# A change to a kernel

A Trainium2 kernel in Tile. Each change is traced through the code before it is run; then its result is given, and at the end why.

## The inputs

From the reference program:

~~~python
D_MODEL = 1024
BATCH = 1
SEQ = 512
DEPTH = 1
PLE_DIM = 256
CHUNK = 128
A_GROUPS = 8
A_GROUP_DIM = D_MODEL // A_GROUPS
A_WIDTH = A_GROUPS * A_GROUP_DIM
B_HEADS = 8
B_QK_DIM = 64
B_V_DIM = 2 * B_QK_DIM
B_QK_WIDTH = B_HEADS * 2 * B_QK_DIM
B_WIDTH = B_HEADS * B_V_DIM
Q_BLOCK = 128
ROPE_THETA = 10000.0
LN_EPS = 1e-5
RMS_EPS = 1e-5
DEEPNORM_ALPHA = (2 * DEPTH) ** 0.25
DEEPNORM_BETA = (8 * DEPTH) ** -0.25
IN_SIZES = (A_WIDTH, A_WIDTH, A_WIDTH, B_QK_WIDTH, B_QK_WIDTH, B_WIDTH, B_WIDTH, D_MODEL, D_MODEL)
IN_WIDTH = sum(IN_SIZES)
IN_OFFSETS = tuple(int(o) for o in np.cumsum(IN_SIZES)[:-1])
B_V_OFFSET = 3 * A_WIDTH + 2 * B_QK_WIDTH
kernel_name = "hybrid_gmlp_diffattn_gated_deepnorm"
_drawn_inputs = setup_inputs
def setup_inputs(seed: int = 0) -> dict:
    key = jax.random.key(seed)
    ks = jax.random.split(key, 24)
    f32 = jnp.float32
    nrm = lambda k, shape, scale: jax.random.normal(k, shape, f32) * scale
    x = nrm(ks[0], (BATCH, SEQ, D_MODEL), 1.0)
    p = nrm(ks[1], (DEPTH, BATCH, SEQ, PLE_DIM), 1.0)
    offset = jax.random.randint(ks[2], (BATCH, 1), 0, 1024, dtype=jnp.int32)
    positions = offset + jnp.arange(SEQ, dtype=jnp.int32)[None, :]
    w_in = nrm(ks[3], (DEPTH, D_MODEL, IN_WIDTH), D_MODEL ** -0.5)
    w_in = w_in.at[:, :, B_V_OFFSET:B_V_OFFSET + B_WIDTH].multiply(DEEPNORM_BETA)
    a_ln_g = 1.0 + nrm(ks[4], (DEPTH, A_WIDTH), 0.05)
    a_ln_b = nrm(ks[5], (DEPTH, A_WIDTH), 0.02)
    a_w_s = nrm(ks[6], (DEPTH, A_GROUPS, CHUNK, CHUNK), CHUNK ** -0.5)
    a_b_s = 1.0 + nrm(ks[7], (DEPTH, A_GROUPS, CHUNK), 0.1)
    b_lam_q1 = nrm(ks[8], (DEPTH, B_QK_DIM), 0.1)
    b_lam_k1 = nrm(ks[9], (DEPTH, B_QK_DIM), 0.1)
    b_lam_q2 = nrm(ks[10], (DEPTH, B_QK_DIM), 0.1)
    b_lam_k2 = nrm(ks[11], (DEPTH, B_QK_DIM), 0.1)
    b_subln_g = 1.0 + nrm(ks[12], (DEPTH, B_V_DIM), 0.05)
    w_branch_a = nrm(ks[13], (DEPTH, A_WIDTH, D_MODEL), A_WIDTH ** -0.5 * DEEPNORM_BETA)
    w_branch_b = nrm(ks[14], (DEPTH, B_WIDTH, D_MODEL), B_WIDTH ** -0.5 * DEEPNORM_BETA)
    w_out = nrm(ks[15], (DEPTH, D_MODEL, D_MODEL), D_MODEL ** -0.5 * DEEPNORM_BETA)
    w_ple = nrm(ks[16], (DEPTH, PLE_DIM, D_MODEL), PLE_DIM ** -0.5 * DEEPNORM_BETA)
    w_ple_gate = nrm(ks[17], (DEPTH, D_MODEL, D_MODEL), D_MODEL ** -0.5)
    ln_g = 1.0 + nrm(ks[18], (DEPTH, D_MODEL), 0.05)
    ln_b = nrm(ks[19], (DEPTH, D_MODEL), 0.02)
    return {"x": x, "p": p, "positions": positions, "w_in": w_in,
            "a_ln_g": a_ln_g, "a_ln_b": a_ln_b, "a_w_s": a_w_s, "a_b_s": a_b_s,
            "b_lam_q1": b_lam_q1, "b_lam_k1": b_lam_k1, "b_lam_q2": b_lam_q2, "b_lam_k2": b_lam_k2,
            "b_subln_g": b_subln_g, "w_branch_a": w_branch_a, "w_branch_b": w_branch_b,
            "w_out": w_out, "w_ple": w_ple, "w_ple_gate": w_ple_gate,
            "ln_g": ln_g, "ln_b": ln_b}
def setup_inputs(seed=0):
    import zlib
    import numpy as np
    out = dict(_drawn_inputs(seed))
    spreads = {}
    factors = {'a_ln_g': 36.242,
     'a_ln_b': 64.0,
     'a_b_s': 8.0,
     'b_lam_q1': 7.441,
     'b_lam_k1': 24.402,
     'b_lam_q2': 38.399,
     'b_lam_k2': 12.436,
     'b_subln_g': 21.502,
     'ln_b': 2.847}
    for name, (base, spread) in spreads.items():
        noise = np.random.default_rng([zlib.crc32(name.encode()), seed]).standard_normal(out[name].shape)
        drawn = base * np.exp(spread * noise) if base else spread * noise
        out[name] = __import__('jax').numpy.asarray(drawn.astype(out[name].dtype))
    for name, factor in factors.items():
        out[name] = (out[name] * factor).astype(out[name].dtype)
    return out
~~~

## The kernel

This version passes the check below. Parts that the changes do not touch are left out, as marked.

~~~python
import heapq
import math
from contextlib import ExitStack
import numpy as np
import concourse.bass as bass
import concourse.tile as tile
from concourse import mybir
from concourse._compat import with_exitstack
from concourse.masks import make_identity
F32 = mybir.dt.float32
F32R = mybir.dt.float32r
BF16 = mybir.dt.bfloat16
I32 = mybir.dt.int32
AF = mybir.ActivationFunctionType
OP = mybir.AluOpType
AX = mybir.AxisListType
P = 128
D = 1024
T = 512
KT = D // P
NT = T // P
NH = 8
DK = 64
HALF = DK // 2
PLE = 256
ALPHA = 2.0 ** 0.25
LAM_INIT = 0.2
EPS = 1e-5
BIG = 1e30
WARM = 9
GATE = 6
ASK = 14
# ... lines 33 to 39 stand in the diff
COMBINE = (10, 10, 13, 11)
TURN = (23, 24, 32, 27)
VALUES = (34, 36, 41, 41)
TAIL = (2, 14, 26, 44)
# ... lines 44 to 62 stand in the diff
RESIDUE = (30, 18)
def two_pi_parts():
    rest, parts = 2.0 * math.pi, []
    for bits in (5, 1, 7, 7):
        e = math.floor(math.log2(rest)) - bits + 1
        q = math.floor(rest / 2.0 ** e) * 2.0 ** e
        parts.append(q)
        rest -= q
    parts.append(float(np.float32(rest)))
    return parts
def feature_units(off, n):
    return [("f", [off + g * P + c for c in range(P)]) for g in range(n)]
# ... lines 75 to 86 stand in the diff
UA, VA, ZA, QO, KO, VO, ZB, GA, GB = (i * D for i in range(9))
QUARTERS = {"11": (0, 1), "21": (2, 3), "12": (4, 5), "22": (6, 7)}
CHAINS = (("a", "11"), ("c", "21"), ("a", "12"), ("b", "22"), ("a", "22"), ("b", "12"), ("a", "21"))
READY = ("11", "21", 0, "22", 1, 2, 3)
MAKING = ((0, "begin", "11"), (2, "begin", "22"), (0, "add", "12"), (2, "add", "12"),
          (1, "begin", 0), (1, "add", "22"), (3, "begin", 1), (3, "add", "21"))
def plan():
    units, steps, made_of = [], [], {}
    def add(name, w, us):
        for u in us:
            steps.append((name, len(units), "", None))
            units.append((w, u))
    def quad(name, w, us):
        first, last = len(units), {}
        units.extend((w, u) for u in us)
        for chain, quarter in CHAINS:
            for j in range(2):
                steps.append((name, first + QUARTERS[quarter][j], chain, last.get((chain, j))))
                last[chain, j] = len(steps) - 1
    def ready_quad(name, w, us):
        first = len(units)
        units.extend((w, u) for u in us)
        for what in READY:
            for j in range(2):
                unit = ("sum", what, j) if isinstance(what, int) else first + QUARTERS[what][j]
                steps.append((name, unit, "xy"[j], None))
        for q, us in QUARTERS.items():
            made_of[q] = [first + u for u in us]
# ... lines 115 to 126 stand in the diff
    quad("gb", "in", token_units(GB))
    quad("pg", "pg", token_units(0))
    add("ple", "ple", [("p", 1), ("p", 0)])
    ready_quad("wb", "b", token_units(0))
    add("wa", "a", token_units(0))
    add("out", "out", token_units(0))
    return units, steps, made_of
UNITS, STEPS, MADE_OF = plan()
FOLLOWS = {step[3]: i for i, step in enumerate(STEPS) if step[3] is not None}
def pack(ws):
    out = np.empty((len(UNITS), P, 1024), np.float32)
    for i, (w, u) in enumerate(UNITS):
        a = ws[w]
        if u[0] == "f":
            cols = u[1]
            if cols[-1] - cols[0] == P - 1:
                s = a[:, cols[0]:cols[0] + P]
            else:
                s = a[:, cols]
            out[i] = s.reshape(KT, P, P).transpose(1, 0, 2).reshape(P, 1024)
# ... lines 147 to 155 left out
def bcast(ap, n, parts=P):
    return bass.AP(tensor=ap.tensor, offset=ap.offset, ap=[[0, parts], [1, n]])
@with_exitstack
def hybrid_layer(ctx: ExitStack, tc: tile.TileContext, a, out: bass.AP):
    nc = tc.nc
    pe, dve, act, pool, sp = nc.tensor, nc.vector, nc.scalar, nc.gpsimd, nc.sync
    ctx.enter_context(tc.manual_schedule())
    consts = ctx.enter_context(tc.tile_pool(name="consts", bufs=1))
    wraw = ctx.enter_context(tc.tile_pool(name="wraw", bufs=3))
    wsp = ctx.enter_context(tc.tile_pool(name="wsp", bufs=4))
    big = ctx.enter_context(tc.tile_pool(name="big", bufs=1))
    psum = ctx.enter_context(tc.tile_pool(name="psum", bufs=1, space=bass.MemoryType.PSUM))
    dram = ctx.enter_context(tc.tile_pool(name="dram", bufs=1, space=bass.MemoryType.DRAM))
    def pbank(tag, bufs):
        return psum.tile([P, T], F32, tag=tag, name=f"ps_{tag}", bufs=bufs)
    def pp():
        return pbank("pp", 3)
    def main_banks():
        return [pp(), pp(), pp(), pbank("tx", 1)]
# ... lines 175 to 178 left out
    def later(n, fn, *args):
        clock[1] += 1
        heapq.heappush(agenda, (clock[0] + n, clock[1], fn, args))
# ... lines 182 to 191 left out
    def three(ps, s_h, s_l, m_h, m_l, first, last, read_within=False):
        product(ps, s_h, m_h, first, False, read_within)
# ... lines 194 to 198 left out
    def cut(h, l, x, alone=False):
        if alone:
            dve.tensor_copy(h, x)
        else:
            act.activation(h, x, AF.Copy)
        dve.tensor_tensor(out=l, in0=x, in1=h.bitcast(F32), op=OP.subtract)
    sums = []
    wsd = dram.tile([4, 2, P, 1024], F32, name="wsd")
    def weights(unit):
        return W[unit] if isinstance(unit, int) else wsd[unit[1], unit[2]]
    def make_sums(at):
        def step(n, what, of, j):
            source = weights(("sum", of, j) if isinstance(of, int) else MADE_OF[of][j])
            if what == "add":
                pool.dma_start(out=wsd[n, j], in_=source, accum_op=OP.add, max_dma_last_dim=4096)
            else:
                sp.dma_start(out=wsd[n, j], in_=source)
        for i, (n, what, of) in enumerate(MAKING):
            for j in range(2):
                later(at[i] + 12 * j, step, n, what, of, j)
    def load(u, pieces=1, first=sp):
# ... lines 220 to 228 left out
        n = 1024 // pieces
        raw[u] = r
        for j in range(pieces):
            queue = sp if j else first
            queue.dma_start(out=r[:, j * n:(j + 1) * n], in_=weights(unit)[:, j * n:(j + 1) * n])
            yield
    def follow(u):
        if u in FOLLOWS:
            raw[FOLLOWS[u]] = raw[u]
            pool.dma_start(out=raw[u], in_=W[STEPS[FOLLOWS[u]][1]], accum_op=OP.add)
# ... lines 239 to 243 left out
    def prep(u, pieces=1):
        if u < len(STEPS) and u not in split:
            run(load(u))
            h, l = parts_of(u)
            n = 1024 // pieces
            for j in range(pieces):
# ... lines 250 to 253 left out
    def spread(u, high=HIGH[0], low=LOW[0]):
# ... lines 255 to 257 left out
        def high_part():
            act.activation(h, raw[u], AF.Copy)
        def low_part():
            dve.tensor_tensor(out=l, in0=raw[u], in1=h.bitcast(F32), op=OP.subtract)
# ... lines 262 to 264 left out
    def next_unit(name):
# ... lines 266 to 273 left out
        return split.pop(u)
    def next_pair(name, i):
# ... lines 276 to 282 left out
        def ask(at, v, fits=lambda chain: True):
            if v < len(STEPS) and fits(STEPS[v][2]):
                later(at, lambda: run(load(v)))
        for v in range(u + 4, u + 8):
            ask(1, v, lambda chain: chain in ("x", "y"))
        within = [bool(v < len(STEPS) and STEPS[v][2]) for v in range(u, u + 6)]
        ask(1 if within[2] else 20, u + 6)
        ask(9, u + 5, lambda chain: chain != "b" and chain != "c")
        ask(12, u + 7, lambda chain: chain != "a" and (chain or within[4]))
        for j, at in enumerate(SPLITS.get(name, SPLITS[""])):
            spread(u + 2 + j, *(BEHIND if i == 5 and j and name != "wb" else at))
        return split.pop(u), split.pop(u + 1)
# ... lines 295 to 297 left out
    def feature_group(ps, name, mh, ml):
        h, l = next_unit(name)
        for k in range(KT):
            s = slice(k * P, (k + 1) * P)
            three(ps, h[:, s], l[:, s], mh[:, k, :], ml[:, k, :], k == 0, k == KT - 1)
    def token_chunk(banks, name, sh, sl):
        for k in range(KT):
# ... lines 305 to 307 left out
            for t in range(NT):
                ts = slice(t * P, (t + 1) * P)
                three(banks[t], sh[:, k, ts], sl[:, k, ts], h[:, m], l[:, m], k == 0, k == KT - 1)
    zeros = big.tile([P, T], BF16, name="zeros", tag="Y")
# ... lines 312 to 315 left out
    xh = big.tile([P, KT, T], F32R, name="xh", tag="X0")
    xl = big.tile([P, KT, T], F32R, name="xl", tag="X1")
    xr = big.tile([P, KT, T], F32, name="xr", tag="U")
    arrive = [load(u, 2, sp if u else act) for u in range(3)]
    next(arrive[0])
    for k in range(KT):
        sp.dma_start(out=xr[:, k, :], in_=a["xT"][k * P:(k + 1) * P, :])
# ... lines 323 to 328 left out
    pool.affine_select(out=mask[:, T - P:], in_=mask[:, T - P:], compare_op=OP.is_ge, fill=-BIG,
                       base=0, pattern=[[-1, P]], channel_multiplier=1)
# ... lines 331 to 338 left out
    lamv = consts.tile([P, 4, DK], F32, name="lamv")
    def load_constants():
        sp.dma_start(out=g08, in_=a["subln_g"].rearrange("a p -> p a"))
        for i, n in enumerate(("q1", "k1", "q2", "k2")):
            sp.dma_start(out=lamv[:, i, :], in_=bcast(a["lam_" + n], DK))
    attn = ExitStack()
    ap_ = attn.enter_context(tc.tile_pool(name="attn", bufs=1))
    v = ap_.tile([P, NT, D], F32, name="v")
    def small(shape, name, bufs=6):
        return consts.tile(shape, F32, name=name, tag=name, bufs=bufs)
    def rope_tables():
        pos = ap_.tile([P, P], I32, name="pos", tag="m", bufs=6)
        ang = ap_.tile([P, P], F32, name="ang", tag="m", bufs=6)
        n = ap_.tile([P, P], F32, name="nn", tag="m", bufs=6)
        made = [ap_.tile([P, P], F32, name="made", tag="m", bufs=6) for _ in range(2)]
        spread_out = dram.tile([2, P, P], F32, name="tables")
        magic = 1.5 * 2.0 ** 23
        near = float(np.float32(2 * math.pi))
        def ask_positions():
            pool.dma_start(out=invf, in_=a["invf"])
            for c in range(NT):
                pool.dma_start(out=pos[c * HALF:(c + 1) * HALF, :],
                             in_=bcast(a["pos"][:, c * P:(c + 1) * P], P, HALF))
# ... lines 362 to 364 left out
        def reduce(parts):
            dve.tensor_scalar(out=n, in0=ang, scalar1=1.0 / (2 * math.pi), scalar2=magic,
                              op0=OP.mult, op1=OP.add)
            dve.tensor_scalar(out=n, in0=n, scalar1=magic, scalar2=None, op0=OP.subtract)
            for c in parts:
                dve.scalar_tensor_tensor(out=ang, in0=n, scalar=-c, in1=ang, op0=OP.mult, op1=OP.add)
        def sines():
            pi32 = float(np.float32(math.pi))
            dve.tensor_scalar(out=ang, in0=ang, scalar1=pi32, scalar2=-pi32, op0=OP.min, op1=OP.max)
            dve.scalar_tensor_tensor(out=n, in0=ang, scalar=-1.0, in1=ang, op0=OP.mult, op1=OP.max)
            act.activation(made[0], ang, AF.Sin)
            act.activation(made[1], n, AF.Sin, bias=halfpi[:, 0:1], scale=-1.0)
        def put():
            for i, t in enumerate(made):
                act.dma_start(out=spread_out[i], in_=t)
# ... lines 380 to 386 stand in the diff
        angles()
        reduce(two_pi_parts())
        yield
        reduce((near, float(np.float32(2 * math.pi - near))))
        sines()
        later(TABLES[0], put)
        later(TABLES[1], get)
        yield
    tables = rope_tables()
    next(tables)
    cuts = [prep(u, 2) for u in range(3)]
    for k in range(KT):
        cut(xh[:, k, :], xl[:, k, :], xr[:, k, :], k == 0)
# ... lines 400 to 406 left out
    def lam_dots():
        junk = small([P, DK], "junk", 1)
        for i in range(2):
            dve.tensor_tensor(out=junk, in0=lamv[:, 2 * i, :], in1=lamv[:, 2 * i + 1, :], op=OP.mult)
            dve.tensor_reduce(out=lamd[:, i:i + 1], in_=junk, axis=AX.X, op=OP.add)
# ... lines 412 to 414 left out
    def lam():
        dve.tensor_tensor(out=neglam, in0=lame[:, 1:2], in1=lame[:, 0:1], op=OP.subtract)
        dve.tensor_scalar(out=neglam, in0=neglam, scalar1=-LAM_INIT, scalar2=None, op0=OP.add)
    tmp = []
    def pairs(turn):
        one, two = [pp(), pp()], [pp(), pbank("tx", 1)]
        return (one, two)[not turn], (one, two)[turn], [pbank("sc", 2) for _ in range(2)]
    def of_parts(h, l, k0, t0):
        def at(t, k):
            ts = slice(t0 + t * P, t0 + (t + 1) * P)
            return h[:, k0 + k, ts], l[:, k0 + k, ts]
        return at
    def of_sum(parts, c):
        def at(t, k):
            ts = slice(t * P, (t + 1) * P)
            return parts[0][:, c, k, ts], parts[1][:, c, k, ts]
        return at
    def operands(h, l, parts):
        s1, s2, n4, s3 = parts if callable(parts[0]) else [of_sum(parts, c) for c in range(4)]
        return (of_parts(h, l, 0, 0), of_parts(h, l, 4, 0), s1, n4, s2, s3, of_parts(h, l, 4, 2 * P))
    def quad(name, left, banks, place, done, last=None):
        X, Y, Z = banks
        kept = {}
        def keep(key, bank):
            kept[key] = tmp[0](key[0])
            act.activation(kept[key], bank, AF.Copy)
        def block(c, t, first, second, op, spare):
            z = place(c, t)
            z = spare if z is None else z
            dve.tensor_tensor(out=z, in0=first, in1=second, op=op)
# ... lines 445 to 447 left out
        def after2(t):
            s1 = kept.pop(("s1", t))
            block(0, t, X[t], s1, OP.add, s1)
# ... lines 451 to 455 left out
        def block_of_6(t):
            s2 = kept.pop(("s2", t))
            block(1, t, Z[t], s2, OP.subtract, s2)
        def after7(t):
            s5 = kept.pop(("s5", t))
            block(1, 2 + t, s5, Y[t], OP.subtract, s5)
        def after4(t):
            z = place(0, 2 + t)
            done(0, 2 + t, tmp[0]("z") if z is None else z, Y[t])
        steps = ((Y, True, after1), (X, True, after2), (Z, True, after5), (Z, False, None),
                 (Y, False, after6), (Y, False, after7), (Y, False, after4))
        for i, (bank, first, after) in enumerate(steps):
            w = next_pair(name, i)
            if i == 6 and last:
                last()
            for t in range(2):
                for k in range(4):
                    h, l = w[k // 2]
                    m = slice((k % 2) * T, (k % 2 + 1) * T)
# ... lines 475 to 481 stand in the diff
        def quarter(k, t):
            return source[:, k:k + 2, t * 2 * P:(t + 1) * 2 * P]
        def piece(kp, j):
            x11, x12 = quarter(2 * kp, 0), quarter(4 + 2 * kp, 0)
            x21, x22 = quarter(2 * kp, 1), quarter(4 + 2 * kp, 1)
            op, x, y = ((OP.subtract, x21, x22), (OP.subtract, made.get(0), x11),
                        (OP.add, made.get(1), x12), (OP.subtract, x11, x21))[j]
            m, h, l = (tile_of(i, j, kp) for i in range(3))
            made[j] = m
            dve.tensor_tensor(out=m, in0=x, in1=y, op=op)
            def store(i, part):
                act.dma_start(out=store_to[i, 2 * j + kp],
                              in_=part.rearrange("p a b -> p (a b)").bitcast(F32))
            def high():
                act.activation(h, m, AF.Copy)
                store(0, h)
            def low():
                dve.tensor_tensor(out=l, in0=m, in1=h.bitcast(F32), op=OP.subtract)
                later(5, store, 1, l)
            later(steps[0], high)
            later(steps[1], low)
# ... lines 503 to 509 stand in the diff
            m.append(ap_.tile([P, T], F32, name="m", tag="m", bufs=6))
            dve.tensor_tensor(out=m[-1], in0=bank, in1=table, op=OP.mult)
        def join():
# ... lines 513 to 547 stand in the diff
                feature_group(bank, name, xh, xl)
            later(at[2 * i], turn, bank, cs)
# ... lines 550 to 556 stand in the diff
        def out_of():
            for i, bank in enumerate(banks):
                act.activation(yb[0][:, 2 * p + i, :], bank, AF.Silu)
        later(at, out_of)
    def attention(p, begin, stretch=1.0):
        todo = {}
        def scores(h, i):
            n = (i + 1) * P
            q, k0, k1 = stacks["q", h], stacks["k", h], stacks["kx", h]
            sc = [pbank("sc", 2) for _ in range(2)]
            for m in range(2):
                for o, kk in enumerate((k0, k1)):
# ... lines 569 to 575 stand in the diff
                                         accum_out=st[:, m:m + 1])
                if m == 0:
                    dve.tensor_scalar(out=st[:, 0:1], in0=st[:, 0:1], scalar1=-math.log(T),
                                      scalar2=None, op0=OP.add)
                act.activation(pr[m][:, :n], pr[m][:, :n], AF.Exp, bias=st[:, m:m + 1], scale=-1.0,
                               accum_out=st[:, 2 + m:3 + m])
            todo[h, i] = pr, st
# ... lines 583 to 596 stand in the diff
        def transposes(h, i):
            n = (i + 1) * P
            ad = todo[h, i]
            tr = pbank("tr", 1)
            for j in range(i + 1):
                pe.transpose(tr[:, j * P:(j + 1) * P], ad[:, j * P:(j + 1) * P], ident)
            at = ap_.tile([P, T], F32, name="at", tag="at", bufs=2)
            act.activation(at[:, :n], tr[:, :n], AF.Copy)
            todo[h, i] = at
        def values(h, i):
            at = todo.pop((h, i))
            if i == 0:
                todo["po", h] = pbank("po", 1)
            po = todo["po", h]
            for j in range(i + 1):
                pe.matmul(po[:, i * P:(i + 1) * P], at[:, j * P:(j + 1) * P],
# ... lines 613 to 619 stand in the diff
            dve.tensor_scalar(out=on, in0=on, scalar1=2.0 ** 64, scalar2=-2.0 ** 64, op0=OP.min, op1=OP.max)
            sq = ap_.tile([P, NT, P], F32, name="sq", tag="at", bufs=2)
            act.activation(sq, on, AF.Square, scale=2.0 ** -8)
            todo["sq", h] = on, sq
        def norm(h):
            on, sq = todo["sq", h]
            ss = small([P, NT], "ss", 2)
            f = small([P, NT], "f", 2)
            ok = small([P, NT], "ok", 2)
            dve.tensor_reduce(out=ss, in_=sq, axis=AX.X, op=OP.add)
            dve.tensor_scalar(out=ok, in0=ss, scalar1=2.0 ** 112, scalar2=None, op0=OP.is_lt)
            dve.tensor_scalar(out=ss, in0=ss, scalar1=2.0 ** 112, scalar2=2.0 ** 16 / P,
                              op0=OP.min, op1=OP.mult)
            dve.tensor_scalar(out=ss, in0=ss, scalar1=EPS, scalar2=None, op0=OP.add)
            pool.tensor_tensor(out=f, in0=ss, in1=mhalf[:, :NT], op=OP.pow)
            pool.tensor_tensor(out=f, in0=f, in1=ok, op=OP.mult)
            todo["f", h] = f
        def scale(h):
            on, _ = todo["sq", h]
            f = todo.pop(("f", h))
            pool.tensor_tensor(out=on, in0=on, in1=f[:, :, None].to_broadcast([P, NT, P]), op=OP.mult)
        def turned(h):
            on, _ = todo.pop(("sq", h))
            tr = pbank("tx" if h < NH - 1 else "tr", 1)
            for i in range(NT):
# ... lines 645 to 647 left out
        at = begin
        for hd in range(2):
            h = 2 * p + hd
            for i in range(NT):
                n = round(at)
# ... lines 653 to 656 left out
                at += PERIOD[i] * stretch
            n += VALUES[NT - 1]
            for d, fn in zip(TAIL, (squares, norm, scale, turned)):
                later(n + d, fn, h)
    later(LAMBDAS[0], load_constants)
    for n, fn in zip(LAMBDAS[1:], (lam_dots, lam_exps, lam)):
        later(n, fn)
    xsy = big.tile([P, 2, 2, 4, 2 * P], F32R, name="xsy", tag="Y")
    pieces = {}
    def sums_of_x(at, steps):
# ... lines 667 to 669 left out
        def place(j, kp, part):
            if j % 2 == 0:
                return xsy[:, j // 2, part, 2 * kp:2 * kp + 2, :]
            i = 4 * (j // 2) + 2 * kp + part
            tag, bufs = (("p0", 3), ("p1", 3), ("at", 2))[i // 3]
            pieces[j, kp, part] = ap_.tile([P, 2, 2 * P], F32R, name="piece", tag=tag, bufs=bufs)
            return pieces[j, kp, part]
        def piece(j, kp):
            if kp == 0 and j < 2:
                raws[j] = ap_.tile([P, 2, 2, 2 * P], F32, name="raw", tag="kq"[j], bufs=3)
            x11, x12 = quarter(2 * kp, 0), quarter(4 + 2 * kp, 0)
            x21, x22 = quarter(2 * kp, 1), quarter(4 + 2 * kp, 1)
            m, other = (raws[i][:, kp] if i in raws else None for i in ((0, 1), (1, 0), (1, 0), (0, 1))[j])
            op, x, y = ((OP.subtract, x21, x22), (OP.subtract, other, x11),
                        (OP.add, m, x12), (OP.subtract, x11, x21))[j]
            dve.tensor_tensor(out=m, in0=x, in1=y, op=op)
            h, l = place(j, kp, 0), place(j, kp, 1)
            def high():
                act.activation(h, m, AF.Copy)
            def low():
# ... lines 690 to 706 stand in the diff
            if j % 2 == 0:
                return tuple(xsy[:, j // 2, part, k, ts] for part in range(2))
            return tuple(pieces[j, k // 2, part][:, k % 2, ts] for part in range(2))
        return at
    sums[:] = [lambda: ap_.tile([P, 1024], F32, name="wa", tag="kx", bufs=3)]
    sums_of_x(SUMS_OF_X, (4, 9))
    first_kq = main_banks()
    for k in range(KT):
        if k % 2 == 0:
            h, l = next_unit("kq")
# ... lines 717 to 725 stand in the diff
            run(load(u + j))
    yb = []
    def place_yb():
        yb.append(big.tile([P, NH, T], F32, name="yb", tag="Y"))
    def place_v(c, t):
        return v[:, t, c * T:(c + 1) * T]
    def v_done(c, t, z, source):
# ... lines 733 to 750 stand in the diff
        rope("k", p)
# ... lines 752 to 779 stand in the diff
    post = ctx.enter_context(tc.tile_pool(name="post", bufs=1))
    sums[:] = [lambda: post.tile([P, 1024], F32, name="wa", tag="wa", bufs=3)]
    tmp[0] = lambda name: post.tile([P, T], F32, name=name, tag="t", bufs=6)
    def sum_tiles():
        return [post.tile([P, 4, 4, 2 * P], F32R, name=n, tag=tag) for n, tag in (("xsh", "P0"), ("xsl", "P1"))]
    xs = sum_tiles()
    of_x = operands(xh, xl, xs)
    load_first_sums("va")
    def load_sum(parts, source, c):
# ... lines 789 to 796 stand in the diff
    aux = post.tile([P, 2, 8, P], F32, name="aux", tag="R")
    wsT, bst = aux[:, 0], aux[:, 1]
    def mask_ws():
        pool.affine_select(out=wsT, in_=wsT, compare_op=OP.is_ge, fill=0.0, base=0,
                           pattern=[[0, 8], [1, P]], channel_multiplier=-1)
    later(190, sp.dma_start, wsT, a["wsT"])
    later(215, sp.dma_start, ga_t, bcast(a["a_ln_g"], D))
    later(240, sp.dma_start, ba_t, bcast(a["a_ln_b"], D))
    later(265, sp.dma_start, bst.rearrange("p g t -> p (g t)"), bcast(a["a_b_s"], D))
    later(290, mask_ws)
    za_groups(range(HELD, KT), lambda: tmp[0]("sz"))
    def rstd_of(st):
        mv = small([P, 2], "mv")
        dve.bn_aggr(out=mv, in_=st)
        dve.tensor_scalar(out=mv[:, 1:2], in0=mv[:, 1:2], scalar1=EPS, scalar2=None, op0=OP.add)
        rs = small([P, 1], "rs")
        pool.tensor_tensor(out=rs, in0=mv[:, 1:2], in1=mhalf[:, 0:1], op=OP.pow)
        return mv, rs
    def va_done(c, t, z, source):
        act.activation(z, source, AF.Gelu)
    def va_norm(t):
        st = small([P, 2, 6], "vst", 4)
        z = va[:, t, :]
        for c in range(2):
            dve.bn_stats(out=st[:, c, :], in_=va[:, t, c * T:(c + 1) * T])
        mv, rs = rstd_of(st)
        def centre():
            dve.scalar_tensor_tensor(out=z, in0=z, scalar=mv[:, 0:1], in1=ga_t,
                                     op0=OP.subtract, op1=OP.mult)
        def shift():
            dve.scalar_tensor_tensor(out=z, in0=z, scalar=rs[:, 0:1], in1=ba_t,
                                     op0=OP.mult, op1=OP.add)
        later(8, centre)
        later(16, shift)
    def spatial(g):
        sa = pbank("tr" if g % 2 else "po", 1)
        for t in range(NT):
            pe.matmul(sa[:, t * P:(t + 1) * P], va[:, t, g * P:(g + 1) * P], wsT[:, g, :],
                      start=True, stop=True)
        def gated():
            y = ua[:, g, :]
            y2 = tmp[0]("y")
            dve.tensor_tensor(out=y2.rearrange("p (n t) -> p n t", n=NT),
                              in0=sa.rearrange("p (n t) -> p n t", n=NT),
                              in1=bst[:, None, g, :].to_broadcast([P, NT, P]), op=OP.add)
# ... lines 842 to 844 left out
    for t in range(NT):
        later(NORM[t], va_norm, t)
    for g in range(KT):
        later(SPATIAL[0] + SPATIAL[1] * g, spatial, g)
    gates = {n: dram.tile([NT, 2, P, T], F32, name=f"gate_{n}") for n in ("ga", "gb")}
    def gate_done(name):
        def done(c, t, z, source):
            act.activation(z, source, AF.Sigmoid)
            sp.dma_start(out=gates[name][t, c], in_=z)
        return done
    quad("ga", of_x, pairs(False), lambda c, t: None, gate_done("ga"))
    quad("gb", of_x, pairs(True), lambda c, t: None, gate_done("gb"))
    phl = []
    def load_p():
        phl.append(post.tile([P, 2, 2, T], F32R, name="phl", tag="R"))
        for k in range(2):
            pt = tmp[0]("pt")
            sp.dma_start(out=pt, in_=a["pT"][k * P:(k + 1) * P, :])
            later(40 + 12 * k, cut, phl[0][:, 0, k, :], phl[0][:, 1, k, :], pt)
    later(64, load_p)
    base = post.tile([P, NT, D], F32, name="base", tag="V")
    def embedding_gate(c, t, z, source):
        act.activation(z, source, AF.Sigmoid)
    quad("pg", of_x, pairs(False), lambda c, t: base[:, t, c * T:(c + 1) * T], embedding_gate)
    gate = {}
    def load_gate(name, c, t):
        gate[name, c, t] = tmp[0]("gate")
        sp.dma_start(out=gate[name, c, t], in_=gates[name][t, c])
    def embed(c, t, bank):
        z = base[:, t, c * T:(c + 1) * T]
        dve.tensor_tensor(out=z, in0=bank, in1=z, op=OP.mult)
    def residue(c, t):
        z = base[:, t, c * T:(c + 1) * T]
        x = tmp[0]("x")
        sp.dma_start(out=x, in_=a["x"][t * P:(t + 1) * P, c * T:(c + 1) * T])
        later(20, lambda: dve.scalar_tensor_tensor(out=z, in0=x, scalar=ALPHA, in1=z,
                                                   op0=OP.mult, op1=OP.add))
    ybh = big.tile([P, KT, T], F32R, name="ybh", tag="X0")
    ybl = big.tile([P, KT, T], F32R, name="ybl", tag="X1")
# ... lines 884 to 888 left out
    banks = other_banks(), [tx, pp(), pp(), pp()]
    for i, (g, half) in enumerate([(g, 0) for g in range(KT)] + [(g, 1) for g in range(4, KT)]):
        later(CUT_YB[0] + CUT_YB[1] * i, cut_yb, g, half)
    for i, c in enumerate((0, 2, 1, 3)):
        later(4 + 22 * i, load_sum, ys, ysd, c)
    for c in (1, 0):
        h, l = next_unit("ple")
        for t in range(NT):
            ts = slice(t * P, (t + 1) * P)
            for k in range(2):
                m = slice(k * T, (k + 1) * T)
                three(banks[c][t], phl[0][:, 0, k, ts], phl[0][:, 1, k, ts], h[:, m], l[:, m], k == 0, k == 1)
            later(1, embed, c, t, banks[c][t])
    ya = []
    def cut_ya(g):
        cut(ya[0][:, g, :], ya[1][:, g, :], ua[:, g, :])
    def begin_ya():
        ya.extend(post.tile([P, KT, T], F32R, name=n, tag=tag) for n, tag in (("yah", "P0"), ("yal", "P1")))
        for g in range(KT):
            later(CUT_YA[0] + CUT_YA[1] * g, cut_ya, g)
    mb = []
    def place_b(c, t):
        if not mb:
            mb.append(big.tile([P, NT, D], F32, name="mb", tag="Y"))
        return mb[0][:, t, c * T:(c + 1) * T]
    def mb_done(c, t, z, source):
        dve.tensor_tensor(out=z, in0=source, in1=gate.pop(("gb", c, t)), op=OP.mult)
    def load_gates_b(c, t, tag):
        two = post.tile([P, 2, T], F32, name="two", tag=tag)
        gate["gb", c, t], gate["gb", c, t + 1] = two[:, 0, :], two[:, 1, :]
        sp.dma_start(out=two, in_=gates["gb"][t:t + 2, c].rearrange("t p n -> p t n"))
    for i, (c, t) in enumerate(((0, 0), (1, 0), (1, 2), (0, 2))):
        later(GATES_B[i], load_gates_b, c, t, "gb"[i % 2])
# ... lines 922 to 924 left out
    lg = post.tile([P, D], F32, name="lg", tag="g")
# ... lines 926 to 935 left out
    def merge_turn(c, t, m):
        bank = pp() if c else pbank("sc", 2)
        for j in range(4):
            pe.transpose(bank[:, j * P:(j + 1) * P], m[:, j * P:(j + 1) * P], ident)
        at = slice(4 * c, 4 * c + 4), slice(t * P, (t + 1) * P)
# ... lines 941 to 944 left out
    for c in range(2):
        banks = main_banks() if c else other_banks()
# ... lines 947 to 966 left out
    banks = other_banks()
# ... lines 968 to 971 left out
    for t in range(NT):
        ts = slice(t * P, (t + 1) * P)
        n = T if t < NT - 1 else T // 2
        for j in range(T // n):
            bank = pp()
# ... lines 977 to 1022 left out
~~~

## The check

Each version is built for the chip and then run in the instruction-level simulator with its race detector on. The run must end, and the outputs must be finite and agree with the reference within bounds. A version can fail by a data race, a semaphore race, a deadlock, NaN or inf, wrong values, a read of memory that it has not written, or a refusal by the build. The simulator fills memory that was never written with NaN and refuses most reads of bytes that still belong to an earlier tile. Tile gives a tile its slot at its first write; tiles of one tag take their slots in the order in which the code first writes them, while other ready work may be reordered; a deadlock over slots is found when the kernel is built.

## Change 1, to the kernel above

~~~diff
--- before.py
+++ after.py
@@ -33,7 +33,9 @@
 EARLY_ASK = ("k", "q", "zb")
 HIGH = (2,)
 LOW = (12,)
-ROPE = (2, 6, 8, 14, 18, 24)
+ROPE = (2, 6, 8, 14, 18)
+STACK = (14, 4)
+SWAP = 172
 BEGIN = 14
 STRETCH = 1.0
 PERIOD = (13, 16, 20, 23)
@@ -44,19 +46,20 @@
 NORM = (4, 50, 148, 172)
 SPLITS = {"wb": ((4, 7), (13, 16)), "": ((1, 4), (8, 12))}
 BEHIND = (8, 14)
+GELU = 22
+SILU = (20,)
 SPATIAL = (222, 22)
 MAKE = (2, 26, 146, 170, 290, 314, 440, 490)
 TABLES = (30, 44)
-TURN_K = (8, 11, 14, 17, 20, 26, 30, 66)
-TURN_Q = (36, 40, 44, 48, 54, 118, 122, 142)
-LAMBDAS = (110, 240, 268, 330)
-FIRST_GATE = 120
-SWAP = 116
-SUMS_OF_X = (60, 66, 76, 82, 126, 132, 190, 200)
-STORES = ((130, 6), (142, 6), (200, 6), (250, 6))
+TURN_K = (8, 11, 14, 17, 20, 26, 30)
+TURN_Q = (36, 40, 44, 48, 54, 60, 64)
+LAMBDAS = (130, 280, 316, 376)
+FIRST_GATE = 168
+SUMS_OF_X = (60, 66, 76, 82, 112, 118, 98, 104)
 SUMS_OF_Y = (90, 120, 150, 180, 250, 268, 286, 304)
-XS = (4, 26)
-HELD = 2
+XS = (2, 8, 30, 13)
+EARLY = 1
+HELD = 3
 CUT_YB = (2, 6)
 CUT_YA = (4, 6)
 GATES_B = (14, 40, 62, 126)
@@ -75,12 +78,8 @@
 def rope_units(off, pair):
     out = []
     for a in range(2):
-        cols = []
-        for hd in range(2):
-            for m in range(2):
-                base = off + (2 * pair + hd) * P + m * DK + a * HALF
-                cols += list(range(base, base + HALF))
-        out.append(("f", cols))
+        first = off + 2 * pair * P + a * HALF
+        out.append(("f", [first + u * DK + r for r in range(HALF) for u in range(4)]))
     return out
 def token_units(off):
     return [("t", off + c * T, kk) for c in range(2) for kk in range(4)]
@@ -115,12 +114,13 @@
     cols = [c for _, u in rope_units(KO, 0) + rope_units(QO, 0) for c in u]
     add("kq", "in", [("c", cols, kk) for kk in range(4)])
     add("zb", "in", feature_units(ZB, 2))
+    add("ua", "in", feature_units(UA, EARLY))
     quad("v", "in", token_units(VO))
     for p in range(1, 4):
         add("k", "in", rope_units(KO, p))
         add("q", "in", rope_units(QO, p))
         add("zb", "in", feature_units(ZB + 2 * p * P, 2))
-    add("ua", "in", feature_units(UA, KT))
+    add("ua", "in", feature_units(UA + EARLY * P, KT - EARLY))
     add("za", "in", feature_units(ZA, 8))
     quad("va", "in", token_units(VA))
     quad("ga", "in", token_units(GA))
@@ -380,7 +380,7 @@
         def get():
             for i, (queue, t) in enumerate(((sp, sn), (pool, cs))):
                 for u in range(4):
-                    queue.dma_start(out=t[u * HALF:(u + 1) * HALF, :].rearrange("f (c j) -> f c j", c=NT),
+                    queue.dma_start(out=t[u:P:4, :].rearrange("f (c j) -> f c j", c=NT),
                                    in_=spread_out[i].rearrange("(c f) j -> f c j", c=NT))
         ask_positions()
         yield
@@ -475,7 +475,6 @@
                     three(bank[t], *left[i](t, k), h[:, m], l[:, m], first and k == 0, k == 3, True)
                 if after:
                     later(1, after, t)
-    xsd = dram.tile([2, 8, P, T], F32, name="xsd")
     ysd = dram.tile([2, 8, P, T], F32, name="ysd")
     def sums_of(source, store_to, tile_of, at, steps):
         made = {}
@@ -503,7 +502,7 @@
         for i, n in enumerate(at):
             later(n, piece, i // 4, i % 4)
     stacks = {}
-    def rope(name, p, banks=None, at=None, swaps=10):
+    def rope(name, p, banks=None, at=None, stack=STACK):
         A, B = banks or (pp(), pp())
         m, parts = [], []
         def turn(bank, table):
@@ -513,35 +512,33 @@
             pool.tensor_tensor(out=m[0], in0=m[0], in1=m[3], op=OP.subtract)
             pool.tensor_tensor(out=m[2], in0=m[2], in1=m[1], op=OP.add)
         def high():
+            parts.append(ap_.tile([P, 4, T], F32R, name="hl", tag="hl"))
             for j in range(2):
-                h = ap_.tile([P, T], F32R, name=f"h{j}", tag=f"h{j}")
-                act.activation(h, m[2 * j], AF.Copy)
-                parts.append(h)
+                act.activation(parts[0][:, j, :], m[2 * j], AF.Copy)
         def low():
+            hl = parts[0]
             for j in range(2):
-                l = ap_.tile([P, T], F32R, name=f"l{j}", tag=f"l{j}")
-                pool.tensor_tensor(out=l, in0=m[2 * j], in1=parts[j].bitcast(F32), op=OP.subtract)
-                parts.append(l)
-        def stack(swaps):
+                pool.tensor_tensor(out=hl[:, 3 - j, :], in0=m[2 * j], in1=hl[:, j, :].bitcast(F32),
+                                   op=OP.subtract)
             for hd in range(2):
-                s = ap_.tile([P, 2, T], F32R, name=name, tag=name, bufs=3)
-                stacks[name, 2 * p + hd] = s
-                for b, src in enumerate((parts[0], parts[1], parts[2], parts[3])):
-                    for i in range(2):
-                        u = 2 * hd + i
-                        queue = pool if name == "q" and p == 0 and i else sp
-                        queue.dma_start(out=s[b * HALF:(b + 1) * HALF, i, :].bitcast(F32),
-                                           in_=src[u * HALF:(u + 1) * HALF, :].bitcast(F32))
-            if name == "k":
-                for hd in range(2):
-                    later(swaps + 10 * hd, swap, 2 * p + hd)
-        def swap(h):
+                later(stack[0] + stack[1] * hd, get, hd)
+        def get(hd):
+            h = 2 * p + hd
+            for n in ("k", "kx") if name == "k" and p else (name,):
+                s = ap_.tile([P, 2, T], F32R, name=n, tag=n, bufs=3)
+                stacks[n, h] = s
+                for i in range(2):
+                    rows = parts[0][2 * hd + i:P:4]
+                    if n == "kx":
+                        rows = rows[:, ::-1]
+                    sp.dma_start(out=s[:, i, :].bitcast(F32), in_=rows.bitcast(F32))
+            if name == "k" and p == 0:
+                later(SWAP + 6 * hd, change_over, h)
+        def change_over(h):
             s = ap_.tile([P, 2, T], F32R, name="kx", tag="kx", bufs=3)
             stacks["kx", h] = s
-            k = stacks["k", h]
-            for b in range(2):
-                sp.dma_start(out=s[b * DK:(b + 1) * DK, :, :].bitcast(F32),
-                             in_=k[(1 - b) * DK:(2 - b) * DK, :, :].bitcast(F32))
+            for b in range(4):
+                sp.dma_start(out=s[b:P:4].bitcast(F32), in_=stacks["k", h][3 - b:P:4].bitcast(F32))
         at = at or ROPE[:2] + ROPE
         for i, bank in enumerate((A, B)):
             if not banks:
@@ -550,7 +547,6 @@
             later(at[2 * i + 1], turn, bank, sn)
         for n, fn in zip(at[4:], (join, high, low)):
             later(n, fn)
-        later(at[7], stack, swaps)
     def gate_b(p, banks, at):
         for bank in banks:
             feature_group(bank, "zb", xh, xl)
@@ -569,7 +565,9 @@
                     pe.matmul(sc[m][:, :n], q[:, m, i * P:(i + 1) * P], kk[:, m, :n],
                               start=o == 0, stop=o == 1)
             pr = [ap_.tile([P, T], F32, name=f"p{m}", tag=f"p{m}", bufs=3) for m in range(2)]
-            st = small([P, 4], "st")
+            if i == 0:
+                todo["st", h] = small([P, NT, 4], "sth", 2)
+            st = todo["st", h][:, i, :]
             for m in range(2):
                 dve.tensor_tensor_reduce(out=pr[m][:, :n], in0=sc[m][:, :n], in1=mask[:, T - n:],
                                          scale=-(DK ** -0.5), scalar=3e38, op0=OP.add, op1=OP.min,
@@ -583,14 +581,11 @@
         def combine(h, i):
             n = (i + 1) * P
             pr, st = todo[h, i]
-            if i == 0:
-                todo["r0", h] = small([P, NT], "r0h", 2)
             r1 = small([P, 1], "r1")
             dve.reciprocal(out=r1, in_=st[:, 3:4])
             rho = small([P, 1], "rho")
             dve.tensor_scalar(out=rho, in0=r1, scalar1=st[:, 2:3], scalar2=neglam[:, 0:1],
                               op0=OP.mult, op1=OP.mult)
-            dve.reciprocal(out=todo["r0", h][:, i:i + 1], in_=st[:, 2:3])
             dve.scalar_tensor_tensor(out=pr[0][:, :n], in0=pr[1][:, :n], scalar=rho[:, 0:1],
                                      in1=pr[0][:, :n], op0=OP.mult, op1=OP.add)
             todo[h, i] = pr[0]
@@ -613,7 +608,8 @@
                           v[:, j, h * P:(h + 1) * P], start=j == 0, stop=j == i)
         def squares(h):
             po = todo.pop(("po", h))
-            r0 = todo.pop(("r0", h))
+            r0 = small([P, NT], "r0h", 2)
+            dve.reciprocal(out=r0, in_=todo.pop(("st", h))[:, :, 2])
             on = ap_.tile([P, NT, P], F32, name="on", tag="on")
             dve.tensor_tensor(out=on, in0=po.rearrange("p (i d) -> p i d", i=NT),
                               in1=r0[:, :, None].to_broadcast([P, NT, P]), op=OP.mult)
@@ -690,17 +686,8 @@
                 dve.tensor_tensor(out=l, in0=m, in1=h.bitcast(F32), op=OP.subtract)
             later(steps[0], high)
             later(steps[1], low)
-        def store(j, part):
-            act.dma_start(out=xsd[part, 2 * j:2 * j + 2].rearrange("e p t -> p e t"),
-                         in_=xsy[:, j // 2, part].rearrange("p (e a) t -> p e (a t)", e=2).bitcast(F32))
-        def store_piece(j, kp, part):
-            act.dma_start(out=xsd[part, 2 * j + kp],
-                         in_=pieces[j, kp, part].rearrange("p a b -> p (a b)").bitcast(F32))
         for i, n in enumerate(at):
             later(n, piece, i // 2, i % 2)
-        for j, (n, apart) in enumerate(STORES):
-            for i in range(2 if j % 2 == 0 else 4):
-                later(n + apart * i, *((store, j, i) if j % 2 == 0 else (store_piece, j, i // 2, i % 2)))
     def of_piece(j):
         def at(t, k):
             ts = slice(t * P, (t + 1) * P)
@@ -717,9 +704,18 @@
         for i, bank in enumerate(first_kq):
             s = slice((k % 2) * T + i * P, (k % 2) * T + (i + 1) * P)
             three(bank, h[:, s], l[:, s], xh[:, k, :], xl[:, k, :], k == 0, k == KT - 1)
-    rope("k", 0, first_kq[:2], TURN_K, SWAP)
+    rope("k", 0, first_kq[:2], TURN_K)
     rope("q", 0, first_kq[2:], TURN_Q)
     gate_b(0, (pbank("tr", 1), pbank("po", 1)), FIRST_GATE)
+    ua = big.tile([P, KT, T], F32, name="ua", tag="U")
+    def ua_out(g, bank):
+        act.activation(ua[:, g, :], bank, AF.Copy)
+    def ua_groups(groups):
+        for g in groups:
+            bank = pp()
+            feature_group(bank, "ua", xh, xl)
+            later(2, ua_out, g, bank)
+    ua_groups(range(EARLY))
     def load_first_sums(name):
         u = min(u for u in range(len(STEPS)) if STEPS[u][0] == name)
         for j in range(2):
@@ -733,18 +729,10 @@
         if source is not z:
             act.activation(z, source, AF.Copy)
     tmp.append(lambda name: ap_.tile([P, T], F32, name=name, tag="m", bufs=6))
-    later(FIRST_GATE - 1, place_yb)
+    later(FIRST_GATE - 24 * EARLY - 1, place_yb)
     quad("v", operands(xh, xl, [of_piece(j) for j in range(4)]),
          ([pp(), pp()], [pbank("sc", 2) for _ in range(2)], [pp(), pbank("tx", 1)]), place_v, v_done)
     sums.clear()
-    ua = big.tile([P, KT, T], F32, name="ua", tag="U")
-    def ua_out(g, bank):
-        act.activation(ua[:, g, :], bank, AF.Copy)
-    def ua_groups(groups):
-        for g in groups:
-            bank = pp()
-            feature_group(bank, "ua", xh, xl)
-            later(2, ua_out, g, bank)
     make_sums(MAKE)
     for p in range(1, 4):
         attention(p - 1, BEGIN)
@@ -752,28 +740,38 @@
         rope("q", p)
         gate_b(p, (pp(), pp()), GATE)
     attention(3, BEGIN, STRETCH)
+    parts_of_y = []
     def of_rope(i, j, kp):
         if kp:
             return post.tile([P, 2, 2 * P], F32R if i else F32, name=f"s{i}", tag="t", bufs=6)
-        tag, bufs = (("m", 6), (f"h{j % 2}", 1), (f"l{j % 2}", 1))[i]
-        return ap_.tile([P, 2, 2 * P], F32R if i else F32, name="s" + tag, tag=tag, bufs=bufs)
+        if i == 0:
+            return ap_.tile([P, 2, 2 * P], F32, name="sm", tag="m", bufs=6)
+        if not parts_of_y:
+            parts_of_y.append(ap_.tile([P, 4, 2, 2 * P], F32R, name="hl", tag="hl"))
+        return parts_of_y[0][:, j % 2 * 2 + i - 1]
     sums_of(yb[0], ysd, of_rope, SUMS_OF_Y, (10, 18))
-    ua_groups(range(KT))
+    ua_groups(range(EARLY, KT))
     def ua_gelu(g):
         act.activation(ua[:, g, :], ua[:, g, :], AF.Gelu)
     def za_groups(groups, tile_of):
         def gate_a(g, bank):
             sz = tile_of()
-            act.activation(sz, bank, AF.Silu)
+            def silu(source):
+                act.activation(sz, source, AF.Silu)
+                later(4, times)
             def times():
                 dve.tensor_tensor(out=ua[:, g, :], in0=ua[:, g, :], in1=sz, op=OP.mult)
-            later(4, times)
+            if g < len(SILU):
+                act.activation(sz, bank, AF.Copy)
+                later(SILU[g], silu, sz)
+            else:
+                silu(bank)
         for g in groups:
             bank = pp()
             feature_group(bank, "za", xh, xl)
             later(2, gate_a, g, bank)
     for g in range(KT):
-        later(4 + 2 * g, ua_gelu, g)
+        later(GELU + 2 * g, ua_gelu, g)
     za_groups(range(HELD), lambda: ap_.tile([P, T], F32, name="sz", tag="m", bufs=6))
     flush(8)
     attn.close()
@@ -789,8 +787,30 @@
         for i, part in enumerate(parts):
             sp.dma_start(out=part[:, c].rearrange("p (e a) t -> p e (a t)", e=2).bitcast(F32),
                          in_=source[i, 2 * c:2 * c + 2].rearrange("e p t -> p e t"))
-    for i, c in enumerate((0, 2, 1, 3)):
-        later(XS[0] + XS[1] * i, load_sum, xs, xsd, c)
+    def sums_again(at, steps):
+        x = {}
+        def ask(kp):
+            if kp:
+                two = post.tile([P, 2, 2, T], F32, name="xt", tag="R")
+                x[kp] = two[:, 0], two[:, 1]
+            else:
+                x[kp] = [post.tile([P, 2, T], F32, name="xt", tag=tag) for tag in "gb"]
+            for i in range(2):
+                k = 4 * i + 2 * kp
+                sp.dma_start(out=x[kp][i], in_=a["xT"][k * P:(k + 2) * P, :].rearrange("(k p) t -> p k t", p=P))
+        def piece(kp, j):
+            x11, x12, x21, x22 = (x[kp][i][:, :, t * 2 * P:(t + 1) * 2 * P] for t in range(2) for i in range(2))
+            c, m, op, first, second = ((0, x22, OP.subtract, x21, x22), (3, x21, OP.subtract, x11, x21),
+                                       (1, x11, OP.subtract, x22, x11), (2, x12, OP.add, x11, x12))[j]
+            h, l = (part[:, c, 2 * kp:2 * kp + 2, :] for part in xs)
+            dve.tensor_tensor(out=m, in0=first, in1=second, op=op)
+            later(steps[0], lambda: act.activation(h, m, AF.Copy))
+            later(steps[1], lambda: dve.tensor_tensor(out=l, in0=m, in1=h.bitcast(F32), op=OP.subtract))
+        for kp in range(2):
+            later(at[0] + at[1] * kp, ask, kp)
+            for j in range(4):
+                later(at[2] + at[3] * (4 * kp + j), piece, kp, j)
+    sums_again(XS, (5, 10))
     va = post.tile([P, NT, D], F32, name="va", tag="V")
     ga_t = post.tile([P, D], F32, name="ga_t", tag="g")
     ba_t = post.tile([P, D], F32, name="ba_t", tag="b")
~~~

### Trace

1. The hunks, in order.
- Constants: ROPE loses one entry; STACK, EARLY=1, GELU and SILU are new. TURN_K, TURN_Q, SWAP, LAMBDAS, FIRST_GATE, SUMS_OF_X, XS and HELD change; STORES goes.
- rope_units: column order becomes (r, u).
- plan: one "ua" unit moves ahead of "v".
- get: tables fill rows u:P:4.
- xsd goes.
- rope: h0, h1, l0, l1 become one tile "hl" [P,4,T]; get and change_over fill k, q and kx.
- scores, combine, squares: r0 now comes from st, a [P,NT,4] tile.
- sums_of_x: the stores go.
- ua is made before v; place_yb moves.
- of_rope: kp=0 parts use one "hl" tile. SILU and GELU are delayed.
- sums_again: xs is recomputed from xT through tags g, b and R.

2. Row layout. Partition 4r+u holds column first+64u+r, with u=2*hd+m. Old base: off+(2*pair+hd)*128+64m+32a, the same column. Pack test: the span is 3*64+31=223, not 127, so the gather branch runs. Tables at `t[u:P:4]` give row 4r+u the value of frequency r. Consistent.

3. Is the parts order right? high fills hl 0,1 with h0,h1; low fills `hl[:, 3 - j, :]`, so 2=l1 and 3=l0. `rows = parts[0][2 * hd + i:P:4]` is [32,4,512], and partition 4r+b of the stack receives part b. q against k gives h0h0+h1h1+l1l1+l0l0; kx is reversed, giving h0l0+h1l1+l1h1+l0h0. All products are present. change_over copies 3-b into b, the same reversal. The destination [128,512] and source [32,4,512] each hold 65,536 elements in matching order. The partition step is in dim 0 on both sides, which is the form the Trainium skill's DMA rules permit; it does not say whether the builder takes unequal shapes or a negative step.

4. Does the one-slot "hl" block? First pair, relative to the rope calls: k low 30, gets 44 and 48; q high 60. Pair p: with 48 ticks of feature groups, k's low is at 66, gets at 80 and 84; q's high at 96+14=110. Every get precedes the next first write. In of_rope, j=0 high is at 100, low 108, its last store 113; j=2 high is at 160. Closed.

5. k and kx slots. Head 3's get is at 84; head 0's last scores are at 14+13+16+20=63. Three slots suffice.

6. SUMS_OF_X puts j=3 (98,104) before j=2 (112,118). j=3 overwrites raw0, last read for j=1 at 82 and by j=0's low at 75. j=2 uses raw1, with j=1's low at 91. Values hold. xr's last sum read is at 118 if source is xr; the `quarter` lines are left out.

7. sums_again. x22:=x21-x22; x21:=x11-x21; x11:=x22-x11; x12:=x11+x12. These are c0, c3, c1 and c2, equal to the old x21-x22, x11-x21, x21-x22-x11 and x21-x22-x11+x12. Last piece is at 30+13*7=121, low at 131. The va quad starts after 5*24=120 ticks and first reads a sum at 168. g, b and R are rewritten at 215, 240 and 190, after 131. g and b hold 4 KiB and R 8 KiB, as before. Fine.

8. st: four slices of one [P,NT,4] tile. Column 2 is written by Exp for each i before squares reads it. Two slots cover heads in turn. za: gate_a 0 runs at 26, silu at 46, times at 50; its gelu is at 22. `times` is defined before `silu(bank)` is called. g=2: gate at 74, times at 76, inside 72+8 of flush.

9. How long is a tick? `later(FIRST_GATE - 24 * EARLY - 1, place_yb)` takes a feature group as 24 ticks, 8 k times 3 products. Set the clock to 0 at the later(LAMBDAS...) calls. The kq loop is 8*4*3=96. gate_b(0) ends at 144; the ua group ends at 168; quad v is 7*2*4*3=168 and ends at 336.

10. yb. out_of is at 144+168=312 and place_yb at 168+143=311. xsy serves quad steps 2 and 3, over at 168+96=264. yb's slot is free. change_over is at 96+44+172=312 and 322, before the first scores at 336+14=350.

11. neglam: is it written before the first combine? `later(n, fn)` with LAMBDAS=(130,280,316,376) places lam at 376, and only lam writes neglam in the printed lines. attention(0, BEGIN) is called at 336, so scores(0,0) falls at 350. The scheduling lines 653-656 are left out, but `n += VALUES[NT - 1]` followed by `n + d` shows these tuples as offsets from n. COMBINE[0]=10 gives combine(0,0) at 360, where it reads `scalar2=neglam[:, 0:1]`.

12. Test the clock on the old code: v ends at 96+48+168=312, combine is at 312+14+10=336, lam at 330. The old order holds by 6 ticks. The new combine moves by 24, one ua group, while lam moves by 46. FIRST_GATE moved by 48, two groups; with two early groups combine would be at 384 and lam at 376 would fit. With EARLY=1 it does not: 360 < 376.

13. Can Tile turn the order round? Dependencies follow the order in which instructions are written. combine, written first, has no writer to wait for; lam becomes a later write that must wait for the read. Both are on the Vector engine, where the Trainium skill gives a strict FIFO queue. The reading tensor_scalar meets bytes of neglam never written. Even the transposes at 373 precede lam, and combine(0,0) is the only reader before 376, since combine(0,1) falls near 350+13+10=373 and also precedes it. That makes two readers, a correction.

14. Weighing. The layout, sums and slots close. The unequal DMA shapes and the reversed slice are open only as builder behaviour. The strongest finding is the read of neglam at ticks 360 and 373 ahead of its write at 376, on every schedule if the left-out product ticks once per call as the 24 implies. The forecast is a read of unwritten memory, with NaN as its consequence.

Verdict before the run: it reads memory that it has not written, or goes out of bounds (chance of passing: 22 in 100).

### Result

The version read memory that it had not written, or went out of bounds.

~~~text
RuntimeError: Attempt to read data for sbuf tensor neglam_192 (id: 34) accessed memory that's uninitialized
~~~

## Trying a fix

Steps 11 to 13 found it: `neglam_192` in the message is the `neglam` read by `combine(0, 0)` at 360, with `lam` only at 376. The last entry of `LAMBDAS` set it off; `lam` must follow `lam_exps` at 316 and precede 360.

~~~diff
--- before.py
+++ after.py
@@ -54,5 +54,5 @@
 TURN_K = (8, 11, 14, 17, 20, 26, 30)
 TURN_Q = (36, 40, 44, 48, 54, 60, 64)
-LAMBDAS = (130, 280, 316, 376)
+LAMBDAS = (130, 280, 316, 346)
 FIRST_GATE = 168
 SUMS_OF_X = (60, 66, 76, 82, 112, 118, 98, 104)
~~~

At 346 `lam` comes 30 ticks after `lam_exps` and 14 before the first `combine`, a wider margin than the 6 ticks of the old kernel, and before `scores(0, 0)` at 350. No tile or slot is added. The remaining risk is a fault that the early stop hid, such as the reversed `kx` rows, the `sums_again` pieces or an accuracy bound; steps 3, 7 and 8 leave little doubt over values. Chance of passing: 88 in 100.

The patched version passed the check.

The run confirms that the read of `neglam` is gone and that no second fault shows in the simulator; the patched version was not run on a chip. The patch cures the fault by order: `lam` really writes first. It gives up only the later place of `lam`, 30 ticks, and keeps the rest of the change. A larger `BEGIN` could also mend it, but would delay every head's scores. The ticks rest on the left-out body of `product`.

## Why change 1 failed

The deciding rule is the check's: a tile must be written before the first Vector engine instruction that reads it, and an instruction traced ahead of the writer has nothing to wait for. Before the change only the tick numbers protected these lines, by a margin of 6. A chip would be harmed too (not run): both instructions are on the Vector engine, whose queue is strict FIFO by the Trainium skill, so leftover bytes would enter the first two blocks of head 0.

The trace in hindsight. Steps 11 to 13 decided it. Step 12's cross-check on the old code and step 13's second reader recount correctly; step 13's first claim, that `combine(0, 0)` is the only reader before 376, is false, and the same step corrects it.

Steps 9 to 12 rest on one tick per product and on `n` as the base of `COMBINE`, both in left-out lines; the message and the passing run bear out the resulting order, not each tick.

Step 3's doubt over the unequal DMA shapes and the reversed slice is settled for the build and simulator, since the patched version differs from the failing one in `LAMBDAS` alone. Step 6's `quarter` source stays unseen, though that version passes with it. No second fault was named.

To carry over. When a change inserts work before a tick-scheduled reader or edits the ticks of its writer, recompute both ticks for the first reader: here 24 ticks for one `ua` group against 46 for `lam` put the read of `neglam` first.
